# A change to a kernel

A Trainium2 kernel in raw Bass. Each change is traced through the code before it is run; then its result is given, and at the end why.

## The inputs

From the reference program:

~~~python
D_MODEL = 1024
BATCH = 1
SEQ = 256
DEPTH = 2
GRID_W = 64
CTX_LEN = 256
HEAD_DIM = 64
EPS = 1e-6
NEG = -1e30
FOURIER_WIDTH = D_MODEL // 2
FOURIER_GROUPS = 4
FOURIER_GROUP_CH = FOURIER_WIDTH // FOURIER_GROUPS
WIN_Q_HEADS = (D_MODEL // 2) // HEAD_DIM
WIN_KV_HEADS = 2
WIN_RADIUS = 128
WIN_BLOCK = 128
EV_IN_WIDTH = FOURIER_WIDTH + (WIN_Q_HEADS + 2 * WIN_KV_HEADS) * HEAD_DIM
EV_OUT_WIDTH = FOURIER_WIDTH + WIN_Q_HEADS * HEAD_DIM
NA_HEADS = D_MODEL // HEAD_DIM
NA_KH = 8
NA_KW = 16
ROPE_THETA = 10000.0
ROPE_FREQS = HEAD_DIM // 4
D_FF = ((8 * D_MODEL // 3 + 255) // 256) * 256
N_EVEN = (DEPTH + 1) // 2
N_ODD = DEPTH // 2
DEPTH_2 = 1
N_META = 16
D_HY = 512
HY_GROUPS = 8
HY_SHORT = 3
HY_EMB = 33
HY_BANDS = (HY_EMB - 1) // 2
HY_FFN = 64
HY_TARGET = 1e-2
HY_DECAY_HI = 0.3
HY_DECAY_LO = 1.5
D_RG = 1024
RG_HEADS = 8
RG_HEAD_DIM = D_RG // RG_HEADS
RG_CONV = 4
RG_C = 8.0
PEER_HEADS = 8
N_KEYS = 128
N_EXPERTS = N_KEYS * N_KEYS
D_KEY = 256
def setup_inputs(seed=0):
    out = dict(first_inputs(seed))
    for name, value in second_inputs(seed + 1).items():
        if name != "x":
            out[name + "_2"] = value
    return out
def setup_inputs(seed=0):
    import zlib
    import numpy as np
    out = dict(_drawn_inputs(seed))
    spreads = {}
    factors = {'norm1_g': 5.924,
     'norm2_g': 3.662,
     'ev_q_norm': 8.0,
     'ev_k_norm': 8.0,
     'ev_sink': 8.0,
     'od_q_norm': 8.0,
     'od_k_norm': 8.0,
     'od_rel_bias': 8.0,
     'g_final_2': 24.985,
     'b_gate_2': 54.832,
     'hy_freq_2': 37.477,
     'rg_gate_b_2': 200.0,
     'g_ffn_2': 200.0,
     'meta_2': 8.0,
     'g_mix_2': 8.0,
     'hy_conv_b_2': 8.0,
     'hy_w1_2': 2.699,
     'hy_b1_2': 2.699,
     'hy_w2_2': 2.814,
     'hy_b2_2': 3.702,
     'hy_w3_2': 2.704,
     'hy_b3_2': 3.581,
     'rg_conv_b_2': 64.0,
     'rg_gate_w_2': 18.192,
     'rg_lambda_2': 60.672}
    for name, (base, spread) in spreads.items():
        noise = np.random.default_rng([zlib.crc32(name.encode()), seed]).standard_normal(out[name].shape)
        drawn = base * np.exp(spread * noise) if base else spread * noise
        out[name] = __import__('jax').numpy.asarray(drawn.astype(out[name].dtype))
    for name, factor in factors.items():
        out[name] = (out[name] * factor).astype(out[name].dtype)
    return out
~~~

## The kernel

This version passes the check below. Parts that the changes do not touch are left out, as marked.

~~~python
from contextlib import ExitStack
import numpy as np
import concourse.bass as bass
from concourse import mybir
F32 = mybir.dt.float32
F32R = mybir.dt.float32r
U32 = mybir.dt.uint32
ALU = mybir.AluOpType
ACT = mybir.ActivationFunctionType
AX = mybir.AxisListType.X
P = 128
D = 1024
DC = D // P
L = 256
C = 256
T = L + C
QT = L // P
FF = 2816
FC = FF // P
# ... lines 20 to 34 left out
RING = 6
PARTS = 3
# ... lines 37 to 77 left out
H0 = 4096
P0 = 8192
SQ0 = 20480
# ... lines 81 to 106 left out
MG0 = 25024
# ... lines 108 to 139 left out
def build(nc, t, out):
    with ExitStack() as ctx:
# ... lines 142 to 146 left out
        with nc.sbuf_tensor("residual_place", [P, H0], F32):
            with nc.sbuf_tensor("ffn_in_parts", [P, 2 * DC * T], F32R) as ffn_in_parts:
# ... lines 149 to 155 left out
        fin = ffn_in_parts[:, :].rearrange("p (h c n) -> p h c n", h=2, c=DC)
# ... lines 157 to 161 left out
        bank = [ctx.enter_context(nc.psum_tensor(f"bank{i}", [P, 512], F32)) for i in range(8)]
        def sem(name):
            return ctx.enter_context(nc.semaphore(name))
        def view(at, *dims, parts=P):
            n = int(np.prod(dims))
            if at >= SMALL0:
                v = small_zone[0:parts, at - SMALL0:at - SMALL0 + n]
            elif at >= TAIL0:
                assert at + n <= SMALL0
                v = tail_zone[0:parts, at - TAIL0:at - TAIL0 + n]
            else:
                assert at + n <= TAIL0
                v = main_zone[0:parts, at:at + n]
            if len(dims) == 2:
                return v.rearrange("p (a b) -> p a b", a=dims[0])
            if len(dims) == 3:
                return v.rearrange("p (a b c) -> p a b c", a=dims[0], b=dims[1])
            if len(dims) == 4:
                return v.rearrange("p (a b c d) -> p a b c d", a=dims[0], b=dims[1], c=dims[2])
            return v
        def small(name):
            return view(SMALL0 + SM[name], dict(SMALLS)[name])
        def par(name, i, parts=P):
            return view(PAR0 + PAR[name] + i, 1, parts=parts)
        ident, ones, block64, perm, iota = (small(n) for n in ("ident", "ones", "block", "perm", "iota"))
# ... lines 187 to 189 left out
        x_in = sem("x_in")
# ... lines 191 to 193 left out
        meta_in = sem("meta_tokens_in")
# ... lines 195 to 199 left out
        squares_ready = sem("squares_ready")
        sumsq_ready = sem("sumsq_ready")
        var_ready = sem("var_ready")
        std_ready = sem("std_ready")
        scaled_ready = sem("scaled_ready")
        normed = sem("normed")
        x_ready = sem("x_ready")
# ... lines 207 to 276 left out
        fin_hi = sem("ffn_input_high_parts")
# ... lines 278 to 295 left out
        X = view(X0, DC, T)
        H = view(H0, DC, T)
        HR = view(HR0, DC, LT)
        N2 = view(N20, DC, L)
        ffn_raw = view(24576, DC, T)
        gate_act = view(COS0, 2, T)
        TERMS = ((0, 0), (0, 1), (1, 0))
        rstd = view(RS0, T)
        MOD = view(MOD0, 2, 48, 2)
        GA = view(GA0, 2, 2, DC, 2)
        silu_c = view(CS_0, DC, 2)
        PR = view(PR0, 44, LT)
# ... lines 308 to 318 stand in the diff
        V = [view(R0, 4, 1, P), view(R0, 4, 8, P)]
        MIXC = [4, 0]
        att_s = view(SQ0, 2, 520)
        att_e = view(SQ0 + 1040, 2, 520)
        att_pt = view(SQ0 + 2080, 2, 4, P)
        mask_e = view(MASKE0, 4, T)
        bias = view(BIAS0, QT, 16, L)
# ... lines 326 to 330 left out
        def units(l):
            for pair in range(ATT[l]["pairs"]):
                for qt in range(ATT[l]["qt"]):
                    for half in range(2):
# ... lines 335 to 340 stand in the diff
            def load(s):
                sp.dma_start(ring[:, (s % RING) * 1024:(s % RING + 1) * 1024], t["stream"][s, :, :]).then_inc(landed[s % RING], 16)
            for s in range(RING):
                load(s)
            def release(s):
# ... lines 346 to 348 left out
                if KIND[s - RING + 1][0]:
                    return tile_free, TILE[name] + dict(TILES)[name]
                return blocks_used, n + 2
            s = RING
            while s < NSLOTS:
# ... lines 354 to 357 left out
                if run < 2 * RING:
# ... lines 359 to 361 left out
                    continue
                with sp.Fori(0, run // RING) as i:
                    for j in range(RING):
                        sp.wait_ge(sem_, i * RING + (v + j))
                        src = t["stream"][bass.ds(i * RING + (s + j), 1), :, :].rearrange("a p n -> p (a n)")
                        r = (s + j) % RING
                        sp.dma_start(ring[:, r * 1024:(r + 1) * 1024], src).then_inc(landed[r], 16)
# ... lines 369 to 374 left out
        def _(pe):
            def weights(s, i=None):
                v = 16 * (s // RING + 1)
                pe.wait_ge(landed[s % RING], v if i is None else i * 16 + v)
                return ring[:, (s % RING) * 1024:(s % RING + 1) * 1024].rearrange("p (k m) -> p k m", k=8)
            def bank_of(n, i=None):
# ... lines 381 to 392 stand in the diff
                    mm.then_inc(tile_ready, 1)
                if start or until:
                    for j in range(start, until or count):
                        tile(j)
                    return
                rounds = count // RING
                if rounds >= 2:
                    with pe.Fori(0, rounds) as i:
                        for j in range(RING):
                            tile(j, i)
                    rest = range(rounds * RING, count)
                else:
                    rest = range(count)
                for j in rest:
                    tile(j)
# ... lines 408 to 418 left out
            def ada(name, j, col, signal=False):
# ... lines 420 to 424 left out
                        mm.then_inc(blocks_used, 1)
                if signal:
# ... lines 427 to 438 stand in the diff
                toks = view(DFTE0 + 256, 2, 2, L)
                pe.wait_ge(even_in, 16 * 4)
                evacuated(pe, "ev_in", 10)
                pe.wait_ge(qk_sums_read, QKN[0])
                for u in range(8):
# ... lines 444 to 446 left out
                    def second(u):
# ... lines 448 to 451 left out
                        fy = view(SQ0 + 4096 + 512 * (u % 2), 2, 2, P)
# ... lines 453 to 469 left out
            def qk_sum(l, j):
                n = sum(QKN[:l]) + j
# ... lines 472 to 475 left out
                pe.matmul(bank[4 + n % 2][:, 0:w], block64, view(SQ0 + off, w), start=True, stop=True).then_inc(qk_sums, 1)
# ... lines 477 to 482 left out
            def v_turn(l, j):
                c0, done = [(9, 0), (16, 1)][l]
                evacuated(pe, ["ev_in", "od_in"][l], c0 + j + 1)
                if done + j >= 2:
                    pe.wait_ge(vt_copied, done + j - 1)
                for kt in range(4):
                    mm = pe.transpose(bank[6 + (done + j) % 2][:, kt * P:(kt + 1) * P],
# ... lines 490 to 533 left out
                        values(i - 3)
                pe.wait_ge(o_copied, u0 + UNITS)
            def split_block(n, i=None):
# ... lines 537 to 548 stand in the diff
                            if k == 0 and n == 0:
                                mm.then_inc(parts_begun, 1)
                    mm.then_inc(tile_ready, 1)
                rounds = 2 * FC // RING
# ... lines 553 to 555 left out
                for j in range(rounds * RING, 2 * FC):
                    tile(j)
            def down(l, w):
                evacuated(pe, f"ffn_gu{l}", 2 * FC)
                name = f"ffn_d{l}"
                for m in range(DC):
                    o = bank_of(TILE[name] + m)
                    for k in range(FC):
                        b = m * FC + k
                        if b % 8 == 0:
                            wb = split_block(ORD[name] + b // 8)
                        for n, (hw, hx) in enumerate(TERMS):
                            mm = pe.matmul(o[:, 0:w], wb[:, hw, b % 8, :], fhid[:, hx, k, 0:w],
                                           start=(k == 0 and n == 0), stop=(k == FC - 1 and n == 2))
# ... lines 570 to 596 stand in the diff
                    v_turn(1, j - 19)
# ... lines 598 to 609 stand in the diff
            w2 = view(FILT0 + LT + HF, HF, parts=HF)
            w3 = view(FILT0 + LT + 2 * HF, 2 * HY, parts=HF + 1)
            hid = view(HID0, 4, LT)
# ... lines 613 to 628 left out
            def dft(n):
                kind, f = n // 3, n % 3
                src = [ut, ut, ks[:, 0], ks[:, 1]][kind]
# ... lines 632 to 635 left out
                for tt in range(3):
                    mm = pe.matmul(bank[4 + k % 2][:, :], table[0:TTW[tt], tt, f * P:(f + 1) * P],
                                   src[0:TTW[tt], tt, :], start=(tt == 0), stop=(tt == 2))
                mm.then_inc(dft_ready, 1)
            project("w_in2a", 16, n0, LT)
# ... lines 641 to 643 left out
            project("w_in2b", 12, n0, LT, until=4)
            pe.wait_ge(hid_sin, 1)
            pe.matmul(bank[4][0:HF, 0:LT], w2, hid[0:HF, 0, :], start=True, stop=True).then_inc(hid_ready, 1)
            project("w_in2b", 12, n0, LT, start=4)
# ... lines 648 to 656 left out
            project("w_in2c", 16, n0, LT, until=6)
# ... lines 658 to 660 left out
            project("w_in2c", 16, n0, LT, start=6)
            pe.wait_ge(yr_ready, 1)
            project("rg_out", 8, view(HFW0, RC, LT)[:, :, META:LT], L)
# ... lines 664 to 683 left out
                mm.then_inc(conv_ready, 1)
            pe.wait_ge(hyena_done, 1)
# ... lines 686 to 694 stand in the diff
                pe.wait_ge(keys_in, 16)
                for tt in range(QT):
# ... lines 697 to 699 left out
                    for j in range(4):
                        mm = pe.matmul(bank[4 + n % 2][:, j * KEYS:(j + 1) * KEYS], q[:, 4 * g + j, tt * P:(tt + 1) * P],
# ... lines 702 to 708 stand in the diff
            pe.wait_ge(picks_ready, 1)
            pe.wait_ge(ks_copied, 8)
# ... lines 711 to 723 left out
            def gate_tokens(i=None):
                def at(v, per):
                    return v if i is None else i * per + v
                for g in range(4):
# ... lines 728 to 731 left out
                    if i is not None:
# ... lines 733 to 743 left out
            def up(e, b, i=None):
                pe.wait_ge(w_lo, B + b + 1 if i is None else i * RING + (B + b + 1))
                w = wp[:, (B + b) % PARTS].rearrange("p h (k m) -> p h k m", k=DC)
# ... lines 747 to 753 left out
            def spread(e, b, i=None, last=False):
                pe.wait_ge(ea_ready, e + 1 if i is None else i * 3 + (e + 1))
                pe.wait_ge(w_lo, B + b + 1 if i is None else i * RING + (B + b + 1))
                for n in range(4):
                    for m, (ha, hw) in enumerate(TERMS):
                        mm = pe.matmul(acc[n][:, :], ap_[:, e % 3, ha, (n // 2) * P:(n // 2 + 1) * P],
                                       wp[:, (B + b) % PARTS, hw, (n % 2) * 512:(n % 2 + 1) * 512], start=False,
# ... lines 761 to 777 left out
        def _(act):
            links = [0]
            def link(ins):
# ... lines 781 to 812 stand in the diff
            def project_in(l, name, j, first):
                b = tile(name, j)
                if first <= j < first + QKN[l]:
                    c, w, g, off = CHUNKS[l][j - first]
                    act.activation(view(SQ0 + off, w), b[:, 0:w], ACT.Square).then_inc(qk_squares, 1)
                act.activation(projections[l][:, j, :], b[:, :], ACT.Copy).then_inc(tile_free, 1)
            def qk_root(l, j):
                c, w, g, off = CHUNKS[l][j]
                act.wait_ge(qk_sums_read, sum(QKN[:l]) + j + 1)
                r = view(R0 + off, w)
                act.activation(r, r, ACT.Sqrt).then_inc(qk_std, 1)
            def v_copy(l, j):
                done = [0, 1][l]
                if j == 0:
                    act.wait_ge(qk_ready, l + 1)
                act.wait_ge(vt_ready, done + j + 1)
                act.activation(V[l][:, :, j, :], bank[6 + (done + j) % 2][:, :].rearrange("p (k n) -> p k n", k=4),
                               ACT.Copy).then_inc(vt_copied, 1)
            def attention(l):
                u0 = l * UNITS
                for i in range(UNITS + 2):
                    if i < UNITS:
# ... lines 835 to 837 left out
                        act.activation(att_e[:, i % 2, 0:T + 1], att_s[:, i % 2, 0:T + 1], ACT.Exp,
                                       bias=stat[:, 1, u0 + i:u0 + i + 1],
# ... lines 840 to 847 left out
            def high(name, b, i=None, parts=None):
                s, n = SLOT[name] + b, ORD[name] + b
                v = 16 * (s // RING + 1)
                act.wait_ge(landed[s % RING], v if i is None else i * 16 + v)
                if n >= PARTS:
                    act.wait_ge(parts_begun, n - PARTS + 2 if i is None else i * RING + (n - PARTS + 2))
                parts = fwp if parts is None else parts
                act.activation(parts[:, n % PARTS, 0, :], ring[:, (s % RING) * 1024:(s % RING + 1) * 1024],
# ... lines 856 to 863 stand in the diff
                        evacuated(act, name, 2 * (m - 1))
                    act.activation(gate_act[:, m % 2, 0:w], b[:, 0:w], ACT.Silu).then_inc(silu_ready, 1)
# ... lines 866 to 873 stand in the diff
            for j in range(10):
                project_in(0, "ev_in", j, 4)
# ... lines 876 to 878 left out
            for u in range(9):
                if u < 8:
# ... lines 881 to 883 left out
                    act.activation(view(SQ0 + 4096 + 512 * (u % 2), 512), bank[4 + u % 2][:, :], ACT.Copy).then_inc(f1_copied, 1)
                if u >= 1:
                    v = u - 1
                    act.wait_ge(f2_ready, v + 1)
# ... lines 888 to 893 stand in the diff
            for j in range(24):
                project_in(1, "od_in", j, 0)
                if 2 <= j < 18:
                    qk_root(1, j - 2)
                if j >= 20:
                    v_copy(1, j - 20)
# ... lines 900 to 905 stand in the diff
            XC, RG, IG, TG = (view(a, RC, LT) for a in (XC0, RG0, IG0, TG0))
            hid = view(HID0, 4, LT)
            ut, uf, kf = view(UT0, 3, HY), view(UF0, 2, 3, HY), view(KF0, 2, 3, HY)
            def split2(a, b):
                for j in range(a, b):
# ... lines 911 to 914 left out
                    elif j < 16:
                        last = act.activation(PR[:, 12 + j, :], p, ACT.Gelu_apprx_tanh)
                    elif j < 28:
                        last = act.activation(PR[:, j - 16, :], p, ACT.Copy)
                    else:
                        last = act.activation(PR[:, j, :], p, ACT.Sigmoid, bias=par("bgate", j - 28))
                    last.then_inc(tile_free, 1)
            def gate_tiles(d):
                if d == 1:
                    act.wait_ge(scanned, 1)
                for m in range(16):
                    p = tile(f"rg_gate{d}", m)[:, 0:LT]
                    act.activation([RG, IG][m // 8][:, m % 8, :], p, ACT.Sigmoid,
                                   bias=par("rgb", 16 * d + m)).then_inc(tile_free, 1)
# ... lines 929 to 965 left out
            MG = view(MG0, DC, L)
# ... lines 967 to 969 left out
            for tt in range(3):
                act.wait_ge(ut_ready, tt + 1)
# ... lines 972 to 980 stand in the diff
                    n = QT * g + tt
                    act.wait_ge(ks_ready, n + 1)
                    act.activation(s[:, tt, g, :], bank[4 + n % 2][:, :], ACT.Copy).then_inc(ks_copied, 1)
            for j in range(16):
                b = tile("wq", j)
# ... lines 986 to 1005 left out
            def gelu(e, i=None):
                act.wait_ge(eu_ready, e + 1 if i is None else i * 3 + (e + 1))
                b = bank[e % 3][:, 0:L]
                act.activation(b, b, ACT.Gelu_apprx_tanh).then_inc(gelu_ready, 1)
            high("peer", 0, None, wp)
            for e in range(3):
                high("peer", 2 * e + 1, None, wp)
                gelu(e)
                high("peer", 2 * e + 2, None, wp)
            with act.Fori(1, KEYS // 3) as i:
                for e in range(3):
                    high("peer", 2 * e + 1, i, wp)
                    gelu(e, i)
                    high("peer", 2 * e + 2, i, wp)
            e = KEYS // 3 * 3
            high("peer", 2 * e + 1, None, wp)
            gelu(e)
            high("peer", 2 * e + 2, None, wp)
            gelu(e + 1)
            high("peer", 2 * KEYS - 1, None, wp)
            act.wait_ge(acc_ready, 1)
            for n in range(4):
                act.activation(view(FS0, 512), bank[4 + n][:, :], ACT.Square, accum_out=stat[:, 0, n:n + 1]).then_inc(ysq_ready, 1)
# ... lines 1029 to 1032 left out
        def _(dve):
# ... lines 1034 to 1038 left out
            def ts(o, a, s1, s2, op0, op1=None):
                if op1 is None:
                    return dve.tensor_scalar(o, a, s1, None, op0)
                return dve.tensor_scalar(o, a, s1, s2, op0, op1)
            def stt(o, a, s, b, op0, op1):
                return dve.scalar_tensor_tensor(out=o, in0=a, scalar=s, in1=b, op0=op0, op1=op1)
            def tt_(o, a, b, op):
                return dve.tensor_tensor(o, a, b, op)
            def mods(l, which):
                a, b = [(0, 16), (16, 48)][which]
                dve.wait_ge(ada_ready, 2 * l + which + 1)
                p = bank[6 if (l, which) == (1, 0) else 7][:, 2 * a:2 * b].rearrange("p (a b) -> p a b", b=2)
                bias_ = view(PAR0 + PAR["ada_b"] + 48 * l + a, b - a, 1).broadcast_to([P, b - a, 2])
                link(tt_(MOD[:, l, a:b], p, bias_, ALU.add))
                link(ts(GA[:, l, which], MOD[:, l, 24 * which + 8:24 * which + 16, :], 1.0, None, ALU.add))
                g = view(PAR0 + PAR[["n1g", "n2g"][which]] + 8 * l, DC, 1).broadcast_to([P, DC, 2])
                link(tt_(GA[:, l, which], GA[:, l, which], g, ALU.mult))
            def norm(k):
                d = norms[k]
                n = d["n"]
                dve.wait_ge(sumsq_ready, k + 1)
# ... lines 1060 to 1081 stand in the diff
            def qk_norm(l):
                base = sum(QKN[:l])
                for j, (c, w, g, off) in enumerate(CHUNKS[l]):
                    r, p = view(R0 + off, w), projections[l][:, c, 0:w]
                    dve.wait_ge(qk_sums, base + j + 1)
                    ts(r, bank[4 + (base + j) % 2][:, 0:w], 1.0 / HD, EPS, ALU.mult, ALU.add).then_inc(qk_sums_read, 1)
                    dve.wait_ge(qk_std, base + j + 1)
                    link(dve.reciprocal(r, r))
                    evacuated(dve, ["ev_in", "od_in"][l], c + 1)
                    last = stt(p, p, par("qkg", g), r, ALU.mult, ALU.mult)
# ... lines 1092 to 1096 left out
                for j, (c, w, g, off) in enumerate(CHUNKS[0]):
                    dve.wait_ge(rot_ready, j + 1)
                    last = tt_(view(SQ0 + off, w), bank[2 + j % 2][:, 0:w], view(SIN0, T), ALU.mult)
# ... lines 1100 to 1102 left out
                tt_(projections[0][:, 4:9, :], view(R0, 5, T), view(SQ0, 5, T), ALU.add).then_inc(qk_ready, 1)
            def attention(l):
# ... lines 1105 to 1109 left out
                for i in range(UNITS + 3):
                    if i < UNITS:
# ... lines 1112 to 1117 left out
                        if l == 0:
                            dve.tensor_copy(s[:, T:T + 1], par("sink", pair + 4 * half))
                            last = stt(s[:, 0:T], b[:, 0:T], HD ** -0.5, mask_e[:, qt, :], ALU.mult, ALU.add)
                        else:
# ... lines 1122 to 1124 left out
                            last = stt(s[:, 0:L], b[:, 0:L], HD ** -0.5, bias[:, qt, 2 * pair + half, :], ALU.mult, ALU.add)
# ... lines 1126 to 1135 left out
                    if 0 <= j < UNITS:
                        pair, qt, half = us[j]
                        h = slice(64 * half, 64 * half + 64)
                        dve.wait_ge(o_ready, u0 + j + 1)
# ... lines 1140 to 1145 stand in the diff
                    last.then_inc(tile_free, 1)
            def low(name, b, i=None, parts=None):
                s, n = SLOT[name] + b, ORD[name] + b
                dve.wait_ge(w_hi, n + 1 if i is None else i * RING + (n + 1))
                parts = fwp if parts is None else parts
                tt_(parts[:, n % PARTS, 1, :], ring[:, (s % RING) * 1024:(s % RING + 1) * 1024],
# ... lines 1152 to 1159 stand in the diff
                    p = tile(name, 2 * m + 1)[:, 0:w]
                    dve.wait_ge(silu_ready, l * FC + m + 1)
                    link(tt_(p, gate_act[:, m % 2, 0:w], p, ALU.mult))
                    link(dve.tensor_copy(fhid[:, 0, m, 0:w], p))
                    tt_(fhid[:, 1, m, 0:w], p, fhid[:, 0, m, 0:w].bitcast(F32), ALU.subtract).then_inc(tile_free, 2)
                    if 2 * m + 4 < 2 * FC:
# ... lines 1166 to 1172 stand in the diff
                    b = tile(name, m)
                    for a, e, s in halves(w):
                        last = stt(X[:, m, a:e], b[:, a:e], MOD[:, l, 40 + m, s:s + 1], X[:, m, a:e], ALU.mult, ALU.add)
# ... lines 1176 to 1178 left out
            norm(0)
# ... lines 1180 to 1183 left out
            residual("ev_out", 0, 16, T)
            norm(1)
            ffn(0, T)
            norm(2)
# ... lines 1188 to 1190 left out
            residual("od_out", 1, 16, L)
            norm(3)
            ffn(1, L)
            evacuated(dve, "ffn_d1", DC)
            dve.tensor_copy(HR[:, :, META:LT], X[:, :, 0:L]).then_inc(x_ready, 1)
            norm(4)
# ... lines 1197 to 1201 left out
            link(ts(sp[:, 2, :], sp[:, 1, :], 2.0, None, ALU.add))
# ... lines 1203 to 1205 left out
            link(ts(sp[:, 3, :], sp[:, 2, :], 1.0 / 17, 1.0 / 15, ALU.mult, ALU.add))
            for odd in (13, 11, 9, 7, 5, 3, 1):
                link(tt_(sp[:, 3, :], sp[:, 3, :], sp[:, 2, :], ALU.mult))
                link(ts(sp[:, 3, :], sp[:, 3, :], 1.0 / odd, None, ALU.add))
            link(tt_(sp[:, 3, :], sp[:, 3, :], sp[:, 1, :], ALU.mult))
            link(ts(sp[:, 4, :], lam, -8.0, 0.0, ALU.mult, ALU.max))
            link(stt(sp[:, 5, :], sp[:, 3, :], 16.0, sp[:, 4, :], ALU.mult, ALU.add))
            XC, RG, IG, TG, HFW = (view(a, RC, LT) for a in (XC0, RG0, IG0, TG0, HFW0))
            rx = PR[:, 12:20, :]
            def rg_conv(d):
                for c in range(RC):
                    last = ts(XC[:, c, :], rx[:, c, :], par("rcw", 32 * d + c), par("rcb", 8 * d + c), ALU.mult, ALU.add)
                link(last)
                for j in range(1, 4):
                    for c in range(RC):
                        w = par("rcw", 32 * d + 8 * j + c)
                        o, i_ = (slice(j, LT), slice(0, LT - j)) if d == 0 else (slice(0, LT - j), slice(j, LT))
                        last = stt(XC[:, c, o], rx[:, c, i_], w, XC[:, c, o], ALU.mult, ALU.add)
# ... lines 1224 to 1226 left out
            def rg_logs(d):
                evacuated(dve, f"rg_gate{d}", 16)
# ... lines 1229 to 1232 left out
            def rg_ratio(d):
                dve.wait_ge(decay_ready, d + 1)
                link(ts(XC, TG, 1.0, None, ALU.add))
                link(dve.reciprocal(XC, XC))
                stt(TG, TG, 2.0, XC, ALU.mult, ALU.mult).then_inc(ratio_ready, 1)
# ... lines 1238 to 1279 left out
            for tt in range(3):
                w = TTW[tt]
                tt_(ks[0:w, 0, tt, :], kf[0:w, 0, tt, :], kf[0:w, 1, tt, :], ALU.add)
                last = tt_(ks[0:w, 1, tt, :], kf[0:w, 0, tt, :], kf[0:w, 1, tt, :], ALU.subtract)
# ... lines 1284 to 1287 left out
            link(tt_(HFW, HFW, TG, ALU.add))
# ... lines 1289 to 1292 left out
            for c in order:
                last = ts(U[:, c, :], PR[:, c, :], par("hcw", 12 + c), par("hcb", c), ALU.mult, ALU.add)
            link(last)
            for c in order:
                last = stt(U[:, c, 1:LT], PR[:, c, 0:LT - 1], par("hcw", c), U[:, c, 1:LT], ALU.mult, ALU.add)
            link(last)
            for c in order:
                last = stt(U[:, c, 0:LT - 1], PR[:, c, 1:LT], par("hcw", 24 + c), U[:, c, 0:LT - 1], ALU.mult, ALU.add)
# ... lines 1301 to 1303 left out
            MG, MT = view(MG0, DC, L), view(MT0, 2, L)
            evacuated(dve, "rg_out", DC)
# ... lines 1306 to 1312 left out
            tt_(yf[:, 0], yf[:, 0], yt[:, 0], ALU.subtract)
            tt_(yf[:, 1], yf[:, 1], yt[:, 1], ALU.add).then_inc(spec_ready, 1)
            YH = view(N0, HC, LT)
            for c in range(HC):
                dve.wait_ge(conv_ready, c + 1)
                link(stt(VX[:, c, :], VX[:, c, :], par("hskip", c), bank[4 + c][:, 0:LT], ALU.mult, ALU.add))
# ... lines 1319 to 1321 left out
            for m in range(DC):
# ... lines 1323 to 1325 left out
                last = tt_(MG[:, m, :], MG[:, m, :], MT[:, m % 2, :], ALU.add)
            last.then_inc(merged, 1)
            for m in range(DC):
                b = tile("w_out2", m)
# ... lines 1330 to 1336 stand in the diff
                for j in rows:
                    last = dve.max(vals(j)[:, 0:8], src(j))
                link(last)
                for j in rows:
                    dve.max_index(idx(j)[:, 0:8], vals(j)[:, 0:8], src(j))
                for j in rows:
                    last = dve.match_replace(rest(j), vals(j)[:, 0:8], src(j), LOWEST)
# ... lines 1344 to 1365 left out
            for g in range(PH // 2):
# ... lines 1367 to 1372 left out
                for j in heads:
                    last = tt_(CD[:, j], TSh[:, j, 0, :].unsqueeze(2).broadcast_to([P, TOPK, TOPK]),
                               TSh[:, j, 1, :].unsqueeze(1).broadcast_to([P, TOPK, TOPK]), ALU.add)
                link(last)
                top(lambda j: CDr[:, j, :], lambda j: CD2[:, j, :], lambda j: CS[:, j, :], lambda j: CI[:, j, :], heads)
                for tt in range(QT):
                    last = tt_(pair_rows(GV, tt, g), pair_rows(CS, tt, g),
                               pair_rows(CS, tt, g)[:, :, 0:1].broadcast_to([P, 2, TOPK]), ALU.subtract)
# ... lines 1381 to 1427 left out
            def activate(e, i=None):
                p = bank[e % 3][:, 0:L]
                dve.wait_ge(gelu_ready, e + 1 if i is None else i * 3 + (e + 1))
                g = gates[:, e, :] if i is None else gates[:, bass.ds(i * 3 + e, 1), :].rearrange("p a t -> p (a t)")
                tt_(p, p, g, ALU.mult).then_inc(a_full, 1)
                dve.wait_ge(a_full, e + 1 if i is None else i * 3 + (e + 1))
# ... lines 1434 to 1438 left out
                dve.wait_ge(a_hi, e + 1 if i is None else i * 3 + (e + 1))
                tt_(ap_[:, e % 3, 1, :], p, ap_[:, e % 3, 0, :].bitcast(F32), ALU.subtract).then_inc(ea_ready, 1)
# ... lines 1441 to 1458 left out
            ts(stat[:, 1, 0:QT], stat[:, 1, 0:QT], 1.0 / D, EPS, ALU.mult, ALU.add).then_inc(yvar_ready, 1)
# ... lines 1460 to 1468 left out
        def _(pool):
            pool.dma_start(view(SMALL0, NSM), t["smalls"][:, :]).then_inc(params_in, 16)
            pool.dma_start(view(PAR0, NPAR), t["params"][:, :]).then_inc(params_in, 16)
            pool.dma_start(X[:, :, 0:L], t["xT"].rearrange("(c p) n -> p c n", p=P)).then_inc(x_in, 16)
            pool.dma_start(X[:, :, L:T], t["ctxT"].rearrange("(c p) n -> p c n", p=P)).then_inc(x_in, 16)
# ... lines 1474 to 1501 left out
            pool.dma_start(HR[:, :, 0:META], t["metaT"].rearrange("(c p) n -> p c n", p=P)).then_inc(meta_in, 16)
            pool.wait_ge(x_ready, 1)
# ... lines 1504 to 1595 left out
    return dict(smalls=smalls, rope_cos=cos, rope_sin=sin, dft_even=dft_even, mask_even=mask_even,
                mask_odd=np.ascontiguousarray(mask_odd), dft_cos=rows(np.cos(a), FQ), dft_sin=rows(np.sin(a), FQ),
                idft_cos=rows(((np.cos(a) * wf) / N).T, LT), idft_sin=rows(((np.sin(a) * wf) / N).T, LT),
                decay=np.concatenate([rows(dec, HY), rows(decb, HY)], 1), hyena_z=z.T.astype(f))
# ... lines 1600 to 1606 left out
def layout(x):
    pair = np.concatenate([np.arange(64) + 64 * h for j in range(4) for h in (j, j + 4)])
    ev_in, ev_out = x["ev_w_in"][0], x["ev_w_out"][0]
    ev_in = np.concatenate([ev_in[:, :512], ev_in[:, 512 + pair], ev_in[:, 1024:]], 1)
    ev_out = np.concatenate([ev_out[:512], ev_out[512 + pair]], 0)
# ... lines 1612 to 1614 left out
        "ev_in": tiled(ev_in), "ev_out": tiled(ev_out),
        "od_in": tiled(x["od_w_in"][0]), "od_out": tiled(x["od_w_out"][0]),
# ... lines 1617 to 1631 left out
    for name, count in STREAM:
# ... lines 1633 to 1679 left out
~~~

## The check

Each version is built for the chip and then run in the instruction-level simulator with its race detector on. The run must end, and the outputs must be finite and agree with the reference within bounds. A version can fail by a data race, a semaphore race, a deadlock, NaN or inf, wrong values, a read of memory that it has not written, or a refusal by the build. The simulator fills memory that was never written with NaN and refuses most reads of bytes that still belong to an earlier tile.

## Change 1, to the kernel above

~~~diff
--- before.py
+++ after.py
@@ -308,11 +308,14 @@
         norms = [
             dict(src=X, n=T, out=H, sq=view(SQ0, DC, T), layer=0, which=0),
             dict(src=X, n=T, out=H, sq=view(SQ0, DC, T), layer=0, which=1),
-            dict(src=X, n=T, out=H, sq=view(SQ0, DC, T), layer=1, which=0),
+            dict(src=X, n=T, out=H, sq=view(H0, DC, T), layer=1, which=0),
             dict(src=X[:, :, 0:L], n=L, out=H[:, :, 0:L], sq=view(SQ0, DC, L), layer=1, which=1),
             dict(src=HR, n=LT, out=view(N0, DC, LT), sq=view(SQB0, DC, LT), gain="gmix"),
             dict(src=HR[:, :, META:LT], n=L, out=N2, sq=view(SQB0, DC, L), gain="gffn"),
         ]
+        BEFORE = {1: "ev_out", 2: "ffn_d0", 3: "od_out", 5: "w_out2"}
+        def squared(k, c):
+            return sum(DC if j in BEFORE else 1 for j in range(k)) + (c + 1 if k in BEFORE else 1)
         def halves(n):
             return [(0, L, 0), (L, T, 1)][:n // L]
         projections = [view(P0, 10, T), view(P0, 24, T)]
@@ -335,6 +338,8 @@
                         yield pair, qt, half
         def evacuated(eng, name, count):
             eng.wait_ge(tile_free, TILE[name] + count)
+        def down_blocks(m):
+            return min(FC, (FC * (m + 1) - 1) // 8 + 3)
         block = ctx.enter_context(nc.Block())
         @block.sync
         def _(sp):
@@ -381,12 +386,14 @@
                 if n >= LB:
                     pe.wait_ge(tile_free, n - LB + 1 if i is None else i * RING + (n - LB + 1))
                 return bank[n % LB]
-            def project(name, count, rhs, w, start=0, until=None):
+            def project(name, count, rhs, w, start=0, until=None, normed_by=None):
                 s0, n0 = SLOT[name], TILE[name]
                 def tile(j, i=None):
                     wb = weights(s0 + j, i)
                     o = bank_of(n0 + j, i)
                     for k in range(DC):
+                        if j == 0 and normed_by is not None:
+                            pe.wait_ge(normed, DC * normed_by + k + 1)
                         mm = pe.matmul(o[:, 0:w], wb[:, k, :], rhs[:, k, :], start=(k == 0), stop=(k == DC - 1))
                         if k == 0:
                             mm.then_inc(blocks_used, 1)
@@ -427,12 +434,21 @@
                     mm.then_inc(ada_ready, 1)
             fill = [[("ada0b", j, 32 + 2 * j, j == 31) for j in range(32)] + [("ada1a", j, 2 * j, j == 15) for j in range(16)],
                     [("ada1b", j, 32 + 2 * j, j == 31) for j in range(32)]]
+            def square_sum(k, c):
+                d = norms[k]
+                pe.wait_ge(squares_ready, squared(k, c))
+                mm = pe.matmul(bank[6][:, 0:d["n"]], ones, d["sq"][:, c, :], start=(c == 0), stop=(c == DC - 1))
+                if c == DC - 1:
+                    mm.then_inc(sumsq_ready, 1)
             def norm(k):
-                d = norms[k]
-                pe.wait_ge(squares_ready, k + 1)
                 for c in range(DC):
-                    mm = pe.matmul(bank[6][:, 0:d["n"]], ones, d["sq"][:, c, :], start=(c == 0), stop=(c == DC - 1))
-                mm.then_inc(sumsq_ready, 1)
+                    square_sum(k, c)
+            def project_and_sum(name, rhs, w, k):
+                for m in range(DC):
+                    project(name, DC, rhs, w, m, m + 1)
+                    if m >= 1:
+                        square_sum(k, m - 1)
+                square_sum(k, DC - 1)
             def fourier():
                 pr = projections[0]
                 chan = view(DFTE0, 2 * P)
@@ -537,12 +553,13 @@
                 pe.wait_ge(w_lo, n + 1 if i is None else i * RING + (n + 1))
                 return fwp[:, n % PARTS].rearrange("p h (k m) -> p h k m", k=DC)
             def gate_up(l, w):
-                pe.wait_ge(normed, 2 * l + 2)
                 name = f"ffn_gu{l}"
                 def tile(j, i=None):
                     wb = split_block(ORD[name] + j, i)
                     o = bank_of(TILE[name] + j, i)
                     for k in range(DC):
+                        if j == 0:
+                            pe.wait_ge(normed, DC * (2 * l + 1) + k + 1)
                         for n, (hw, hx) in enumerate(TERMS):
                             mm = pe.matmul(o[:, 0:w], wb[:, hw, k, :], fin[:, hx, k, 0:w],
                                            start=(k == 0 and n == 0), stop=(k == DC - 1 and n == 2))
@@ -570,27 +587,27 @@
                             if b % 8 == 0 and n == 0:
                                 mm.then_inc(parts_begun, 1)
                     mm.then_inc(tile_ready, 1)
+                    if l == 0 and m >= 1:
+                        square_sum(2, m - 1)
+                if l == 0:
+                    square_sum(2, DC - 1)
             pe.wait_ge(params_in, 32)
             pe.wait_ge(cond_ready, 1)
             for j in range(16):
                 ada("ada0a", j, 2 * j, j == 15)
             norm(0)
-            pe.wait_ge(normed, 1)
             for j in range(10):
-                project("ev_in", 10, H, T, j, j + 1)
+                project("ev_in", 10, H, T, j, j + 1, normed_by=0)
                 if j >= 5:
                     qk_sum(0, j - 5)
             fourier()
             v_turn(0, 0)
             attention(0)
-            project("ev_out", 8, H, T)
-            norm(1)
+            project_and_sum("ev_out", H, T, 1)
             gate_up(0, T)
             down(0, T)
-            norm(2)
-            pe.wait_ge(normed, 3)
             for j in range(24):
-                project("od_in", 24, H, T, j, j + 1)
+                project("od_in", 24, H, T, j, j + 1, normed_by=2)
                 if 1 <= j <= 16:
                     qk_sum(1, j - 1)
                 if j >= 19:
@@ -598,12 +615,11 @@
             for j in range(5, 8):
                 v_turn(1, j)
             attention(1)
-            project("od_out", 8, H[:, :, 0:L], L)
-            norm(3)
+            project_and_sum("od_out", H[:, :, 0:L], L, 3)
             gate_up(1, L)
             down(1, L)
             norm(4)
-            pe.wait_ge(normed, 5)
+            pe.wait_ge(normed, DC * 5)
             n0 = view(N0, DC, LT)
             z = view(FILT0, LT, parts=EMB)
             w1 = view(FILT0 + LT, HF, parts=EMB)
@@ -686,9 +702,7 @@
             yh = view(N0, HC, LT)
             packed("hy_out", DC, HC, lambda m, k: yh[:, k, META:LT], L)
             pe.wait_ge(merged, 1)
-            project("w_out2", 8, view(MG0, DC, L), L)
-            norm(5)
-            pe.wait_ge(normed, 6)
+            project_and_sum("w_out2", view(MG0, DC, L), L, 5)
             q, kt_ = view(Q0, 16, L), view(KEYT0, 16, KEYS)
             def key_scores(g):
                 evacuated(pe, "wq", 4 * g + 4)
@@ -702,7 +716,7 @@
                                        kt_[:, 4 * g + j, :], start=True, stop=True)
                     mm.then_inc(ks_ready, 1)
             for j in range(16):
-                project("wq", 16, N2, L, j, j + 1)
+                project("wq", 16, N2, L, j, j + 1, normed_by=5)
                 if j % 4 == 0 and j >= 4:
                     key_scores(j // 4 - 1)
             key_scores(3)
@@ -781,32 +795,31 @@
                 links[0] += 1
                 ins.then_inc(act_chain, 1)
                 act.wait_ge(act_chain, links[0])
+            def square(k, c):
+                evacuated(act, BEFORE[k], c + 1)
+                act.activation(norms[k]["sq"][:, c, :], norms[k]["src"][:, c, :], ACT.Square).then_inc(squares_ready, 1)
             def norm(k):
                 d = norms[k]
-                if k == 0:
-                    act.wait_ge(x_in, 32)
-                elif k == 4:
-                    act.wait_ge(x_ready, 1)
-                    act.wait_ge(meta_in, 16)
-                else:
-                    evacuated(act, ["ev_out", "ffn_d0", "od_out", "", "w_out2"][k - 1], DC)
-                act.activation(d["sq"], d["src"], ACT.Square).then_inc(squares_ready, 1)
+                if k not in BEFORE:
+                    if k == 0:
+                        act.wait_ge(x_in, 32)
+                    else:
+                        act.wait_ge(x_ready, 1)
+                        act.wait_ge(meta_in, 16)
+                    act.activation(d["sq"], d["src"], ACT.Square).then_inc(squares_ready, 1)
                 act.wait_ge(var_ready, k + 1)
                 act.activation(rstd[:, 0:d["n"]], rstd[:, 0:d["n"]], ACT.Sqrt).then_inc(std_ready, 1)
-                if k in (1, 3):
-                    act.wait_ge(scaled_ready, k + 1)
-                    for c in range(DC):
-                        for a, b, s in halves(d["n"]):
-                            last = act.activation(fin[:, 0, c, a:b], ffn_raw[:, c, a:b], ACT.Identity,
-                                                  bias=MOD[:, d["layer"], 24 + c, s:s + 1])
-                    last.then_inc(fin_hi, 1)
-                elif k < 4:
-                    act.wait_ge(scaled_ready, k + 1)
-                    for c in range(DC):
-                        for a, b, s in halves(d["n"]):
-                            shift = MOD[:, d["layer"], 24 * d["which"] + c, s:s + 1]
+                if k >= 4:
+                    return
+                for c in range(DC):
+                    act.wait_ge(scaled_ready, DC * k + c + 1)
+                    for a, b, s in halves(d["n"]):
+                        shift = MOD[:, d["layer"], 24 * d["which"] + c, s:s + 1]
+                        if k in (1, 3):
+                            last = act.activation(fin[:, 0, c, a:b], ffn_raw[:, c, a:b], ACT.Identity, bias=shift)
+                        else:
                             last = act.activation(d["out"][:, c, a:b], d["out"][:, c, a:b], ACT.Identity, bias=shift)
-                    last.then_inc(normed, 1)
+                    last.then_inc(fin_hi if k in (1, 3) else normed, 1)
             def tile(name, j):
                 act.wait_ge(tile_ready, TILE[name] + j + 1)
                 return bank[(TILE[name] + j) % LB]
@@ -856,8 +869,7 @@
                                ACT.Copy).then_inc(w_hi, 1)
             def ffn(l, w):
                 name = f"ffn_gu{l}"
-                for b in range(PARTS):
-                    high(name, b)
+                high(name, PARTS - 1)
                 for m in range(FC):
                     b = tile(name, 2 * m)
                     if m >= 2:
@@ -866,8 +878,20 @@
                     for b in (2 * m + 3, 2 * m + 4):
                         if b < 2 * FC:
                             high(name, b)
-                for b in range(FC):
-                    high(f"ffn_d{l}", b)
+                done = 0
+                for m in range(DC):
+                    until = down_blocks(m)
+                    for b in range(done, until):
+                        high(f"ffn_d{l}", b)
+                    done = until
+                    if l == 0:
+                        square(2, m)
+            def before_ffn(l):
+                for c in range(DC):
+                    if c == DC - 1:
+                        for b in range(PARTS - 1):
+                            high(f"ffn_gu{l}", b)
+                    square(2 * l + 1, c)
             act.wait_ge(params_in, 32)
             act.activation(silu_c, view(PAR0 + PAR["c"], DC, 2), ACT.Silu).then_inc(cond_ready, 1)
             norm(0)
@@ -888,6 +912,7 @@
                     act.activation(H[:, v // 2, (v % 2) * L:(v % 2 + 1) * L], bank[6 + v % 2][:, 0:L], ACT.Copy).then_inc(f2_copied, 1)
             v_copy(0, 0)
             attention(0)
+            before_ffn(0)
             norm(1)
             ffn(0, T)
             norm(2)
@@ -900,6 +925,7 @@
             for j in range(4, 8):
                 v_copy(1, j)
             attention(1)
+            before_ffn(1)
             norm(3)
             ffn(1, L)
             norm(4)
@@ -972,9 +998,11 @@
                 act.activation(ut[0:TTW[tt], tt, :], bank[6 + tt % 2][0:TTW[tt], :], ACT.Copy).then_inc(ut_copied, 1)
             for n in range(6):
                 dft_copy(n)
+            for c in range(DC):
+                square(5, c)
             norm(5)
             q = view(Q0, 16, L)
-            act.wait_ge(normed, 6)
+            act.wait_ge(normed, DC * 6)
             s = view(S0, QT, 4, 512)
             def key_scores(g):
                 for tt in range(QT):
@@ -1060,22 +1088,27 @@
                 ts(rstd[:, 0:n], bank[6][:, 0:n], 1.0 / D, EPS, ALU.mult, ALU.add).then_inc(var_ready, 1)
                 dve.wait_ge(std_ready, k + 1)
                 link(dve.reciprocal(rstd[:, 0:n], rstd[:, 0:n]))
+                shift = lambda c, s: MOD[:, d["layer"], 24 * d["which"] + c, s:s + 1]
+                def low_part(c):
+                    dve.wait_ge(fin_hi, DC * (k // 2) + c + 1)
+                    for a, b, s in halves(n):
+                        last = stt(fin[:, 1, c, a:b], ffn_raw[:, c, a:b], shift(c, s),
+                                   fin[:, 0, c, a:b].bitcast(F32), ALU.add, ALU.subtract)
+                    last.then_inc(normed, 1)
                 for c in range(DC):
-                    if k < 4:
-                        o = ffn_raw if k in (1, 3) else d["out"]
-                        for a, b, s in halves(n):
-                            last = stt(o[:, c, a:b], d["src"][:, c, a:b], GA[:, d["layer"], d["which"], c, s:s + 1],
-                                       rstd[:, a:b], ALU.mult, ALU.mult)
-                    else:
-                        last = stt(d["out"][:, c, :], d["src"][:, c, :], par(d["gain"], c), rstd[:, 0:n], ALU.mult, ALU.mult)
-                last.then_inc(scaled_ready if k < 4 else normed, 1)
+                    if k >= 4:
+                        stt(d["out"][:, c, :], d["src"][:, c, :], par(d["gain"], c), rstd[:, 0:n],
+                            ALU.mult, ALU.mult).then_inc(normed, 1)
+                        continue
+                    o = ffn_raw if k in (1, 3) else d["out"]
+                    for a, b, s in halves(n):
+                        last = stt(o[:, c, a:b], d["src"][:, c, a:b], GA[:, d["layer"], d["which"], c, s:s + 1],
+                                   rstd[:, a:b], ALU.mult, ALU.mult)
+                    last.then_inc(scaled_ready, 1)
+                    if k in (1, 3) and c >= 1:
+                        low_part(c - 1)
                 if k in (1, 3):
-                    dve.wait_ge(fin_hi, k // 2 + 1)
-                    for c in range(DC):
-                        for a, b, s in halves(n):
-                            last = stt(fin[:, 1, c, a:b], ffn_raw[:, c, a:b], MOD[:, d["layer"], 24 + c, s:s + 1],
-                                       fin[:, 0, c, a:b].bitcast(F32), ALU.add, ALU.subtract)
-                    last.then_inc(normed, 1)
+                    low_part(DC - 1)
             def tile(name, j):
                 dve.wait_ge(tile_ready, TILE[name] + j + 1)
                 return bank[(TILE[name] + j) % LB]
@@ -1140,6 +1173,9 @@
                         dve.tensor_copy(H[h, MIXC[l] + pair, qt * P:(qt + 1) * P], bank[4 + j % 2][h, 0:P]).then_inc(o_copied, 1)
             def residual(name, l, chunk, w):
                 for m in range(DC):
+                    if m == DC - 1:
+                        for n in range(PARTS - 1):
+                            low(f"ffn_gu{l}", n)
                     b = tile(name, m)
                     for a, e, s in halves(w):
                         last = stt(X[:, m, a:e], b[:, a:e], MOD[:, l, chunk + m, s:s + 1], X[:, m, a:e], ALU.mult, ALU.add)
@@ -1152,8 +1188,7 @@
                     parts[:, n % PARTS, 0, :].bitcast(F32), ALU.subtract).then_inc(w_lo, 1)
             def ffn(l, w):
                 name = f"ffn_gu{l}"
-                for b in range(PARTS):
-                    low(name, b)
+                low(name, PARTS - 1)
                 for m in range(FC):
                     if 2 * m + 3 < 2 * FC:
                         low(name, 2 * m + 3)
@@ -1166,7 +1201,7 @@
                         low(name, 2 * m + 4)
                 name, done = f"ffn_d{l}", 0
                 for m in range(DC):
-                    until = min(FC, (FC * (m + 1) - 1) // 8 + 3)
+                    until = down_blocks(m)
                     for b in range(done, until):
                         low(name, b)
                     done = until
@@ -1330,7 +1365,7 @@
                 last = tt_(HR[:, m, META:LT], HR[:, m, META:LT], b[:, 0:L], ALU.add)
                 last.then_inc(tile_free, 1)
             norm(5)
-            dve.wait_ge(normed, 6)
+            dve.wait_ge(normed, DC * 6)
             link(dve.tensor_copy(n2p[:, 0], N2))
             tt_(n2p[:, 1], N2, n2p[:, 0].bitcast(F32), ALU.subtract).then_inc(n2_split, 1)
             def top(src, rest, vals, idx, rows):
~~~

### Trace

1. The hunks in order.
 - `norms[2]["sq"]` moves from SQ0 to H0; `BEFORE` and `squared` give new counts for `squares_ready`.
 - `down_blocks` is named.
 - `project` gains `normed_by`, a wait per chunk on tile 0.
 - PE: `square_sum` (bank 6) and `project_and_sum`; per-chunk `normed` waits in `gate_up`; `square_sum(2, ...)` inside `down(0)`; `normed` thresholds times 8.
 - ACT: `square` per chunk, a per-chunk shift, `before_ffn`, and down-weight `high` calls interleaved with `square(2, m)`.
 - DVE: per-chunk `scaled_ready`/`normed`, `low_part` one chunk behind, two `low` calls inside `residual`, and `down_blocks`.

2. `squares_ready` counts. ACT adds 1 for k=0, 8 for k=1 in `before_ffn(0)`, 8 for k=2 in `ffn(0)`, 8 for k=3, 1 for k=4 and 8 for k=5, in that program order. `squared(0,c)`=1; `squared(1,0)`=2 and `squared(1,7)`=9; `squared(2,0)`=10; `squared(3,7)`=25; `squared(4,c)`=26; `squared(5,7)`=34. Every threshold names exactly its own square.

3. `normed`, `scaled_ready`, `fin_hi`. Each norm now gives 8 to `normed`: ACT for k=0 and 2, DVE for 1, 3, 4 and 5. PE waits 1..8, 9..16, 17..24, 25..32, then 40, then 41..48; ACT and DVE wait 48. `scaled_ready` runs to 32 and ACT's last wait is `DC * 3 + 8`. `fin_hi` reaches 16, with DVE waiting 1..8 and 9..16. Could an increment from one engine meet a wait meant for the other? ACT's increments for k=2 follow `sumsq_ready` 3, which PE gives after it consumed `normed` 16. The producer changes only across a completed chain.

4. The square buffer at H0. Who still uses H during `down(0)`? `ffn_in_parts` has 2*8*512 = 8192 words and appears to start after the 4096-word `residual_place`, so its high half shares H. Its last reader is `gate_up(0)`. `square(2,0)` waits `evacuated(act, "ffn_d0", 1)`, which needs a finished down tile. The Trainium skill's TensorE page says matmuls complete in program order, so `gate_up` is finished. `fhid`, read by `down`, is separate from `fin`, which it is computed from.
 DVE then writes `d["out"]`=H over the squares only after `sumsq_ready` 3, attached to the last ones-matmul. The in-place reuse is ordered.

5. Bank 6 now fills earlier. Its accumulation starts at c=0 and stays open while projection tiles go to `bank[n % LB]`. `qk_sum` uses banks 4/5 and `v_turn` 6/7, neither inside `project_and_sum` or `down`. PSUM start clears bits only in its own bank.
 Could `square_sum(1,0)` overwrite the ada1a result that `mods(1,0)` reads from bank 6? It waits for tile_free of ev_out tile 0, given by DVE in `residual`. The `mods` call sites are in left-out lines. Between `residual("ev_out", ...)` and `norm(2)` the DVE body prints only `norm(1)` and `ffn(0, T)`, and norm 2 needs GA[1,0]; so the call precedes the residual, and its linked read has ended. For k=5, banks 4..7 of the convolution were read before `merged`, which precedes the first w_out2 tile.

6. Early weight splitting. `before_ffn(0)` performs squares 0..6, then `high` 0 and 1, then square 7. DVE frees tiles 0..6, then `low(0)` and `low(1)` wait `w_hi` 1 and 2, then tile 7. ACT's square 6 needs only tile_free 7, already given by DVE. No circle. The two blocks' ring slots follow ev_out's blocks 2 and 3, both consumed while tiles up to 4 start, if the stream is contiguous there.
 Layer 1 has ORD = 44+22 = 66. `high` 66 waits `parts_begun` 65 and 67 waits 66, the last down block begun; both are met in `down(0)`. Block 68 waits 67, the first matmul of `gate_up(1)`. That one stays after `norm(3)`, where PE can begin on `w_lo` 67 and `normed` 25. Moving exactly `PARTS - 1` blocks avoids the deadlock.

7. Where is `fwp`? Its allocation is left out. Its earlier users' regions (attention, V, bias) are quiet: the ev_out/od_out tile_free follows both PE's and DVE's attention. It cannot overlap `ffn_raw`, since before the change ACT wrote `fwp` while DVE's low-part reads of `ffn_raw` were not ordered against it. An overlap with the k=1/k=3 squares at SQ0 (20480..24576) is not excluded by printed lines.

8. Down loop. m=0: until = 21//8+3 = 5. ACT's block 4 waits for block 2 to begin, which is b=16 in tile 0. m=1: until 8, and block 7 waits for block 5 at b=40, inside 22..43. m=7: min(22, 24) = 22. So the highs for m end within PE's tile m, then `square(2,m)` waits DVE's residual, whose `low` calls have the same limits. PE runs tile m before `square_sum(2, m-1)`, and that square needs only tile m-1. After tile 7 comes the sum for 7. No circle.

9. DVE `norm`. `low_part(c-1)` reads `ffn_raw[c-1]`, DVE's own write. `fin_hi` for that chunk follows ACT's wait on `scaled_ready`, so the write has completed. The lambda's `shift(c, s)` index 24*1+c equals the old 24+c. Both halves increment once, on `last`. Outputs `fin[:,1]` are fresh before PE's `normed` wait for that chunk, and `fin[:,0]` is covered by the same chain.
 For k=0 and 2, ACT edits H[c] in place after `scaled_ready`, and PE waits for that chunk in tile 0; later tiles come after all eight.

10. `gate_up` under `Fori`: 44//6 = 7 rounds, and tile 0 of each round repeats waits at constants already passed. `project(..., m, m + 1)` always has a true `until`, so m=0 runs just tile 0. `blocks_used` keeps its count. Operands are one-chunk slices of forms used before, legal for ACT, PE and DVE.

11. Norm 5. Squares go to SQB0 while PE may still read MG (25024..27072) for later w_out2 tiles. Before, ACT waited for all eight tiles. Would SQB0 overlap MG0? SQB0 is left out, so this cannot be closed. For k=1 and 3 the analogous place closes: SQ0 is outside H (4096..8192), and `att_pt` readers finished before ev_out tile 0. HR chunk c is written before its tile_free. Pool waits on `normed`, if any, are also left out.

12. Weighing. All counts agree, no circular wait appears, and values are unchanged. The riskiest proven access is `square(2, c)` into H, closed by `evacuated(act, BEFORE[k], c + 1)` and by `sumsq_ready` before DVE overwrites it. What remains is placement of SQB0 and `fwp`; a fault there would be a data race. The forecast is a pass.

Verdict before the run: it passes the check (chance of passing: 77 in 100).

### Result

The version passed the check.

## Why change 1 passed

A near version deadlocked:

~~~text
DeadlockException: Deadlock detected!
simulate(): machine quiescent with 33 timeline(s) still parked — deadlock:
  core 0 I-10975: parked on SemWait { wait: SyncWait { sync_type: semaphore, id: 126, ant_name: Some("tile_free"), wait_mode: sem_ge_imm, wait_value: Some(154), wait_reg: None }, receive_overhead_ns: 8 }
  core 0 I-276: parked on SemWait { wait: SyncWait { sync_type: semaphore, id: 126, ant_name: Some("tile_free"), wait_mode: sem_ge_imm, wait_value: Some(102), wait_reg: None }, receive_overhead_ns: 0 }
[cut]
~~~

From that version to this one:

~~~diff
--- before.py
+++ after.py
@@ -870,4 +870,5 @@
             def ffn(l, w):
                 name = f"ffn_gu{l}"
+                high(name, PARTS - 1)
                 for m in range(FC):
                     b = tile(name, 2 * m)
@@ -889,5 +890,5 @@
                 for c in range(DC):
                     if c == DC - 1:
-                        for b in range(PARTS):
+                        for b in range(PARTS - 1):
                             high(f"ffn_gu{l}", b)
                     square(2 * l + 1, c)
@@ -1174,5 +1175,5 @@
                 for m in range(DC):
                     if m == DC - 1:
-                        for n in range(PARTS):
+                        for n in range(PARTS - 1):
                             low(f"ffn_gu{l}", n)
                     b = tile(name, m)
@@ -1188,4 +1189,5 @@
             def ffn(l, w):
                 name = f"ffn_gu{l}"
+                low(name, PARTS - 1)
                 for m in range(FC):
                     if 2 * m + 3 < 2 * FC:
~~~

The easiest place to break was the early weight splitting at layer 1. `high` waits for `parts_begun` at `n - PARTS + 2`, which is n - 1. `ffn_gu0` and `ffn_d0` hold 44 + 22 = 66 blocks, so the next blocks are 66, 67 and 68, and they wait for 65, 66 and 67. The first 66 increments come by the end of `down(0)`. The 67th is the first matmul of `gate_up(1)`.

`for b in range(PARTS - 1):` keeps block 68 out of `before_ffn`. `high(name, PARTS - 1)` in `ffn` runs it after `norm(3)`.

With `range(PARTS)`, ACT stops at block 68 before `square(3, 7)`. PE then waits in `square_sum(3, 7)` for `squares_ready` 25 and never starts `gate_up(1)`. DVE waits in `low` for `w_hi` 69 and never frees the last `od_out` tile. Layer 0 escapes because its blocks are below `PARTS`. The message shows waits on `tile_free` 102 and 154. If tiles are numbered in program order, 10 + 8 + 44 + 8 + 24 + 8 = 102 is that last `od_out` tile, and 44 + 8 more gives 154. The message does not name the engines, so their parts are likely. The rule comes from the code's own counts.

The trace in hindsight. The forecast was right. Step 6 decided it: it found that block 68 waits for 67, the first matmul of `gate_up(1)`, and that moving `PARTS - 1` blocks avoids the circle. The near version's deadlock bears this out. Step 12 ranked `square(2, c)` into H as riskiest, while the near version broke at the place of step 6. Steps 5, 6, 7 and 11 leaned partly on left-out lines: the `mods` calls, the stream order, the place of `fwp` and `SQB0`. The pass settles in the simulator the doubts on `fwp` and `SQB0`; it says nothing of the chip.

To carry over. When buffer-filling work moves ahead of a step that the consumer still needs, compute each moved block's wait for a free buffer at every layer, and move only blocks whose count is reached before that consumer's next wait.
